# A change to a kernel

A Trainium2 kernel in raw Bass. Each change is traced through the code before it is run; then its result is given, and at the end why.

## The inputs

From the reference program:

~~~python
D_MODEL = 2048
BATCH = 1
SEQ = 256
DEPTH = 2
W_CONV = D_MODEL // 2
HEAD_DIM = 64
N_Q_HEADS = (D_MODEL // 2) // HEAD_DIM
N_KV_HEADS = N_Q_HEADS // 4
GQA_GROUP = N_Q_HEADS // N_KV_HEADS
W_ATT = N_Q_HEADS * HEAD_DIM
W_KV = N_KV_HEADS * HEAD_DIM
W_MIX = W_CONV + W_ATT
IN_SPLITS = [W_CONV, W_CONV, W_CONV, W_ATT, W_KV, W_KV, W_ATT]
W_IN = sum(IN_SPLITS)
CONV_WIDTH = 31
CONV_PAD = CONV_WIDTH // 2
WINDOW = 128
BLK = 128
NUM_BUCKETS = 32
MAX_DISTANCE = 128
PLE_DIM = 256
EPS = 1e-6
NEG = -1e30
N_MIXERS = 2
BLOCK = 128
NEG_INF = -1e30
RMS_EPS = 1e-6
FOX_HEAD_DIM = 64
FOX_HEADS = D_MODEL // FOX_HEAD_DIM
FOX_WIDTH = FOX_HEADS * FOX_HEAD_DIM
FOX_IN = 4 * FOX_WIDTH + FOX_HEADS
SWA_HEAD_DIM = 64
SWA_Q_HEADS = D_MODEL // SWA_HEAD_DIM
SWA_KV_HEADS = SWA_Q_HEADS // 8
SWA_GROUP = SWA_Q_HEADS // SWA_KV_HEADS
SWA_WINDOW = 128
SWA_WIDTH = SWA_Q_HEADS * SWA_HEAD_DIM
SWA_KV_WIDTH = SWA_KV_HEADS * SWA_HEAD_DIM
ROPE_THETA = 500000.0
def setup_inputs(seed=0):
    out = dict(first_inputs(seed))
    for name, value in second_inputs(seed + 1).items():
        if name != "x":
            out[name + "_2"] = value
    return out
def setup_inputs(seed=0):
    import zlib
    import numpy as np
    out = dict(_drawn_inputs(seed))
    spreads = {}
    factors = {'norm_g': 5.873,
     'conv_b': 4.519,
     'cln_g': 7.49,
     'cln_b': 8.0,
     'sink': 8.0,
     'pe_g': 4.456,
     'norm_g_2': 6.484,
     'swa_sinks_2': 35.066,
     'final_g_2': 7.501}
    for name, (base, spread) in spreads.items():
        noise = np.random.default_rng([zlib.crc32(name.encode()), seed]).standard_normal(out[name].shape)
        drawn = base * np.exp(spread * noise) if base else spread * noise
        out[name] = __import__('jax').numpy.asarray(drawn.astype(out[name].dtype))
    for name, factor in factors.items():
        out[name] = (out[name] * factor).astype(out[name].dtype)
    return out
~~~

## The kernel

This version passes the check below. Parts that the changes do not touch are left out, as marked.

~~~python
from contextlib import ExitStack, contextmanager
import numpy as np
import concourse.bass as bass
from concourse import mybir
F32 = mybir.dt.float32
F32R = mybir.dt.float32r
ALU = mybir.AluOpType
ACT = mybir.ActivationFunctionType
AX = mybir.AxisListType
P = 128
S = 256
D = 2048
KT = D // P
NB = S // P
CH = 512
CT = CH // P
RING = 4
PK = 2
PIECES = KT // PK
AHEAD = 3
HD = 64
GH = CH // HD
QSCALE = float(HD) ** -0.5
EPS = 1e-6
NEG = -1e30
WC = 1024
CC = WC // P
TAPS = 31
# ... lines 29 to 36 stand in the diff
FH = 32
C_VAL, C_GLU, C_Z, C_Q, C_KV, C_GATE = 0, 2, 4, 6, 8, 9
# ... lines 39 to 58 left out
    def inc(self, name, by=1):
        self.n[name] = self.n.get(name, 0) + by
        self.latest = name
        return self.sems[name], by
    def dma(self, name):
        self.n[name] = self.n.get(name, 0) + 16
        return self.sems[name], 16
    def again(self, name, back=0):
# ... lines 67 to 73 left out
    def see(self, name, by=1):
        self.skip(name, by)
        return self.again(name)
    def own(self):
        return self.again(self.latest)
    def skip(self, name, by=1):
        self.n[name] = self.n.get(name, 0) + by
    @contextmanager
    def loop(self, eng, name, turns):
        before = dict(self.n)
# ... lines 84 to 97 left out
def row_to_partitions(ap, n):
    return bass.AP(tensor=ap.tensor, offset=ap.offset, ap=[[0, n]] + [list(d) for d in ap.ap])
def two_blocks(nc, x, p, norm_g, w_in, conv_w, conv_b, cln_g, cln_b, sink, rel_bias, w_out, w_pe, pe_g,
               w_pg, final_g, norm_g_2, fox_w_in_2, fox_b_f_2, fox_w_out_2, swa_w_in_2, swa_sinks_2,
               swa_w_out_2, final_g_2, ident_c, tri_c, onehot_c, band_c, masks_c, rope_c, rot_c, out):
    depth = w_in.shape[0]
    per_layer = 11 + 4 + 4 + 4
    with ExitStack() as ctx:
        def sb(name, shape, dt=F32):
# ... lines 107 to 121 left out
        gate = sb("gate", [CT, S])
# ... lines 123 to 125 left out
        cacc = sb("cacc", [CC, S])
# ... lines 127 to 129 left out
        ident = sb("ident", [P])
        ones = sb("ones", [P])
# ... lines 132 to 137 left out
        gains = sb("gains", [8, KT])
        both_gains = sb("both_gains", [KT])
        cw = sb("cw", [CC, depth, TAPS])
        cvec = sb("cvec", [3, depth, CC])
        sinks = sb("sinks", [depth * 16 + 32])
# ... lines 143 to 145 left out
        es = sb("es", [GH, NB])
# ... lines 147 to 156 left out
        onehot, relt, band = kk[0:32, 0, :], kk[0:16, 1, :], v[0:16, 0, :]
        relb = v[0:32, 1, 0:16]
        z = [b[:, :, :].rearrange("p a (j s) -> p (a j) s", s=S) for b in (v, kk)]
        vec_rows = cacc[:, 0, 0:P]
        cvec_rows = cacc[0:3 * depth * CC, 1, 0:P]
        conv_rows = cacc[0:depth * TAPS, 2:6, :].rearrange("p a b -> p (a b)")
        G = [bank("g0", 2), bank("g1", 2)]
        SB = bank("scores")
        TB = bank("weights_t")
        OB = bank("att_out")
        MB = bank("misc")
# ... lines 168 to 170 left out
        ck_d = nc.dram_tensor("ck_scratch", [FH, S], F32, kind="Internal").ap()
# ... lines 172 to 196 left out
        sin_, sout = rows(swa_w_in_2[0]), rows(swa_w_out_2[0])
        ORDER = (None, None, None, None, C_KV, C_Q, C_Q + 1, C_GATE, C_GATE + 1, C_Z, C_Z + 1)
        ATT_HALF, CONV_HALF = (4, 5, 6, 7), (0, 1, 2, 3)
# ... lines 200 to 205 stand in the diff
            t = Tally(sems, PER)
            piece = [0]
            def load(src):
# ... lines 209 to 213 left out
                dst = stage[:, slot, 0:int(np.prod(src.shape[1:]))]
# ... lines 215 to 220 left out
            def chunk(w, col, order=INORDER, before=None):
                for n, i in enumerate(order):
                    if before and n in before:
                        before[n]()
                    load(w(PK * i, PK * i + PK, col))
# ... lines 226 to 228 left out
            def x_part(g):
                def go():
                    cols = slice(g * CH, (g + 1) * CH)
# ... lines 232 to 237 stand in the diff
                                     ap=[[1, P], [REL, GH], [1, CM]])
                    sp.dma_start(cm[:, :, :], sp_src).then_inc(*t.dma("bias_in"))
                def bias0():
                    sp.wait_ge(*t.again("rel_out"))
                    sp.sem_inc(sems["waited"], 1)
                    sp.wait_ge(*t.again("maxed"))
                    sp.sem_inc(sems["waited"], 1)
                    bias(0)
                def bias1():
                    sp.wait_ge(*t.see("maxed"))
                    sp.sem_inc(sems["waited"], 1)
                    bias(1)
                wi = lambda a, b, c: win[:, l, a:b, c * CH:(c + 1) * CH]
                vg = win[:, l, :, 0:2 * WC].rearrange("p k (h n c) -> p k h n c", h=2, c=S)
# ... lines 252 to 258 stand in the diff
                        before = {4: bias1}
                    if n < 4:
# ... lines 261 to 301 left out
            def swa_keys(g):
# ... lines 303 to 308 left out
                sp.dma_start(v[:, :, 0:HD], v_d.rearrange("(b p) (g e) -> p g b e", p=P, e=HD)[:, g]).then_inc(*t.dma("keys_in"))
# ... lines 310 to 312 left out
            with t.loop(sp, "swa", 3) as g:
                chunk(wg_d, g, before={7: lambda: swa_keys(g)})
# ... lines 315 to 322 stand in the diff
                sp.dma_start(out[0, b * P:(b + 1) * P, :], u[:, b * D:(b + 1) * D]).then_inc(*t.dma("out_done"))
            sp.wait_ge(*t.again("out_done"))
            sp.sem_inc(sems["waited"], 1)
# ... lines 326 to 336 left out
        def _(pe):
            t = Tally(sems, PER)
            piece = [0]
            def gemm_piece(kind, acc, xh, xl, i, order, first, last, slots):
# ... lines 341 to 343 left out
                for n in range(PK):
# ... lines 345 to 355 left out
                    if kind in ("N", "KV"):
                        width = CH if kind == "N" else S
                        for b in range(NB):
                            for m, (w, xx) in enumerate(terms):
                                at = b * CH if kind == "N" else CH + b * S
# ... lines 361 to 367 left out
                    if slots:
# ... lines 369 to 383 stand in the diff
            def taken():
                pe.wait_ge(*t.again("gemm_free", 1))
            def stats(sums=1):
# ... lines 387 to 474 left out
            def turn_x(g):
                def go():
# ... lines 477 to 479 left out
                    for n in range(4):
                        dst = x_bank(g, n)
                        for b in range(NB):
                            k = 4 * g + n
                            mm = pe.transpose(dst[:, b * P:(b + 1) * P], u[:, b * D + k * P:b * D + (k + 1) * P], ident[:, :])
                    mm.then_inc(*t.inc("x_turned"))
# ... lines 486 to 500 stand in the diff
                mm.then_inc(*t.inc("vec_turned"))
                t.skip("vec_done")
                pe.matmul(SB[0:16, :], relb, onehot, start=True, stop=True).then_inc(*t.inc("rel_ready"))
                t.skip("rel_bias_done")
            pe.wait_ge(*t.see("ident_in", 16))
# ... lines 506 to 511 stand in the diff
                flip = l % 2
# ... lines 513 to 546 left out
                def values1(g):
                    return lambda j, kb: v[:, kb, (2 * g + j // 4) * HD:(2 * g + j // 4 + 1) * HD]
                def keys_there():
# ... lines 550 to 572 stand in the diff
                for c in range(4):
                    chunk("T", A, (p1, p0)[c % 2], ready=c == 0)
                t.skip("h_new", 4)
            A, B = XY if depth % 2 == 0 else XY[::-1]
# ... lines 577 to 635 left out
            swa_values = lambda j, kb: v[:, kb, 0:HD]
# ... lines 637 to 639 left out
            chunk("T", A, 1, work={2: [stats()], 6: [spread_rs()], 10: [turn_keys]})
            with t.loop(pe, "swa", 3):
# ... lines 642 to 649 stand in the diff
                    stats()()
# ... lines 651 to 664 left out
        def _(dve):
            t = Tally(sems, PER)
            def split():
                if not t.loops and t.n["w_split"] >= RING + TOTAL:
                    return
                slot = t.n["w_split"] % RING
                dve.wait_ge(*t.see("w_rounded"))
                dve.tensor_tensor(w_lo[:, slot, :], stage[:, slot, :], w_hi[:, slot, :].bitcast(F32), ALU.subtract).then_inc(*t.inc("w_split"))
            def chunk(hooks=None, pieces=PIECES):
                for i in range(pieces):
                    split()
                    for step in (hooks or {}).get(i, ()):
                        step()
            def evac(parity, how, pieces=PIECES):
                def go():
                    dve.wait_ge(*t.see("gemm_done", pieces))
                    dve.wait_ge(*t.again("gemm_free"))
                    how(g4(parity))
                return go
            def scaled(dst, k=1.0):
                def how(g):
                    dve.wait_ge(*t.own())
                    dve.scalar_tensor_tensor(out=dst, in0=g, scalar=k, in1=spread(rs[:, 0:S], 0, CT),
                                                op0=ALU.mult, op1=ALU.mult).then_inc(*t.inc("gemm_free"))
                return how
# ... lines 690 to 695 left out
                        dve.tensor_scalar(v[:, b, 0:S], g[:, 2 + b, :], rs[:, S + b:S + b + 1], None, ALU.mult).then_inc(*t.inc("gemm_free" if b else "dve_step"))
                return how
            def var():
                def go():
                    dve.wait_ge(*t.see("stat_done"))
                    dve.wait_ge(*t.own())
                    dve.tensor_scalar(rs[:, S:], MB[:, 0:NB], 1.0 / D, EPS, ALU.mult, ALU.add).then_inc(*t.inc("var_ready"))
# ... lines 703 to 713 left out
                    dve.tensor_tensor(s_[:, 0:2, :], s_[:, 0:2, :], s_[:, 2:4, :], ALU.add).then_inc(*t.inc("dve_step"))
# ... lines 715 to 718 left out
                        dve.tensor_tensor(s_[:, 0, :], s_[:, 0, :], s_[:, 1, :], ALU.add).then_inc(*t.inc("dve_step"))
# ... lines 720 to 723 left out
                def go():
                    for k in range(4 * g, 4 * g + 4):
                        dve.wait_ge(*t.see("x_rounded"))
                        dve.scalar_tensor_tensor(out=dst[1][:, k, :], in0=h[:, k, :], scalar=gain(k),
                                                 in1=dst[0][:, k, :].bitcast(F32), op0=ALU.mult,
                                                 op1=ALU.subtract).then_inc(*t.inc("operand_ready" if k % 4 == 3 else "dve_step"))
# ... lines 730 to 753 left out
                    dve.tensor_tensor(top[:, :, :], mx[:, :, :], s8, ALU.max).then_inc(*t.inc("dve_step"))
                    dve.wait_ge(*t.own())
                    dve.tensor_scalar(nbias[:, :, :], top[:, :, :], -1.0, None, ALU.mult).then_inc(*t.inc("dve_step"))
# ... lines 757 to 765 left out
                        dve.tensor_tensor(d, d, es[:, 4 * lot:4 * lot + 4, :], ALU.add).then_inc(*t.inc("dve_step"))
# ... lines 767 to 783 left out
            def low_of(src, dst_hi, dst_lo):
                def go():
                    dve.wait_ge(*t.see("y_rounded"))
                    dve.tensor_tensor(dst_lo, src, dst_hi.bitcast(F32), ALU.subtract).then_inc(*t.inc("operand_ready"))
                return go
            def x_new(g):
                def go():
# ... lines 791 to 793 left out
                    else:
                        for n, src in enumerate((SB, TB)):
                            k = 4 * g + 2 * n
                            dve.tensor_copy(h[:, k:k + 2, :], src[:, :].rearrange("p (j s) -> p j s", j=2)).then_inc(
                                *t.inc("h_new" if n else "dve_step"))
# ... lines 799 to 809 stand in the diff
                return lambda k: both_gains[:, k:k + 1] if n == 4 else gains[:, n, k:k + 1]
# ... lines 811 to 826 stand in the diff
                def val_glu(n):
                    def how(g):
# ... lines 829 to 834 left out
                def glu_mul(n):
# ... lines 836 to 851 left out
                def taps(first, n):
                    def go():
                        for m in range(first, first + n):
# ... lines 855 to 857 left out
                            src = glu[:, c, k:k + S]
                            if k == 0:
                                dve.tensor_scalar(cacc[:, c, :], src, cw[:, c, l, 0:1], cvec[:, 0, l, c:c + 1],
                                                  ALU.mult, ALU.add).then_inc(*t.inc("dve_step"))
                            else:
                                dve.wait_ge(*t.again("dve_step", 1))
                                dve.scalar_tensor_tensor(out=cacc[:, c, :], in0=src, scalar=cw[:, c, l, k:k + 1],
                                                         in1=cacc[:, c, :], op0=ALU.mult, op1=ALU.add).then_inc(*t.inc("dve_step"))
                            if m == 2 * TAPS - 1:
# ... lines 867 to 878 stand in the diff
                    dve.tensor_tensor(pe_lo[:, :, :], MB[:, :].rearrange("p (k s) -> p k s", k=2),
# ... lines 880 to 912 stand in the diff
                    if s == 0:
# ... lines 914 to 918 left out
                def ln_total():
# ... lines 920 to 922 left out
                        dve.tensor_tensor(sq[:, 0:n, :], sq[:, 0:n, :], sq[:, n:2 * n, :], ALU.add).then_inc(*t.inc("dve_step"))
                        dve.wait_ge(*t.own())
                    dve.tensor_tensor(mean[:, :], sq[:, 0, :], sq[:, 1, :], ALU.add).then_inc(*t.inc("ln_sum"))
# ... lines 926 to 940 left out
                    dve.tensor_tensor(d, d, z[s], ALU.mult).then_inc(*t.inc("conv_gated"))
                def conv_low(s):
                    low_of(cacc[:, 4 * s:4 * s + 4, :], b_hi_[:, 4 * s:4 * s + 4, :], b_lo_[:, 4 * s:4 * s + 4, :])()
                def halves(f):
                    return [lambda: f(0), lambda: f(1)]
                def add_h(parity, g):
                    def how(acc):
                        dve.wait_ge(*t.own())
                        d = h[:, 4 * g:4 * g + 4, :]
                        dve.tensor_tensor(d, d, acc, ALU.add).then_inc(*t.inc("gemm_free"))
                    return evac(parity, how, HP)
                def h_low(g):
                    return low_of(h[:, 4 * g:4 * g + 4, :], a_hi_[:, 4 * g:4 * g + 4, :], a_lo_[:, 4 * g:4 * g + 4, :])
                def e_gain(g):
                    def go():
                        dve.wait_ge(*t.own())
                        for k in range(4 * g, 4 * g + 4):
                            dve.scalar_tensor_tensor(out=ue[:, k, :], in0=ue[:, k, :], scalar=gains[:, 2 + l, k:k + 1],
# ... lines 959 to 968 stand in the diff
                chunk({0: [take_rs, add_h(p1, 2)], 1: [h_low(2)], 2: [e_gain(0)], 3: [e_gain(1)]}, HP)
                def add_e(g):
                    def go():
                        t.skip("gemm_done", PIECES)
                        dve.wait_ge(*t.see("gemm_free"))
                        dve.wait_ge(*t.own())
                        dve.tensor_tensor(gate[:, :, :], gate[:, :, :], ue[:, 4 * g:4 * g + 4, :], ALU.mult).then_inc(*t.inc("dve_step"))
# ... lines 976 to 988 left out
                def go():
                    for k in range(4 * g, 4 * g + 4):
                        dve.scalar_tensor_tensor(out=h[:, k, :], in0=h[:, k, :], scalar=gains[:, 4, k:k + 1], in1=rs2[:, 0:S],
                                                 op0=ALU.mult, op1=ALU.mult).then_inc(*t.inc("dve_step"))
# ... lines 993 to 996 left out
                dve.tensor_scalar(rs2[:, S:], MB[:, 0:NB], 1.0 / D, EPS, ALU.mult, ALU.add).then_inc(*t.inc("dve_step"))
                dve.tensor_scalar(rs[:, S:], MB[:, NB:2 * NB], 1.0 / D, None, ALU.mult).then_inc(*t.inc("dve_step"))
# ... lines 999 to 1001 left out
                dve.tensor_tensor(rs[:, S:], rs[:, S:], mx[:, 0, :], ALU.mult).then_inc(*t.inc("dve_step"))
# ... lines 1003 to 1008 left out
                dve.tensor_copy(rs2[:, 0:S], MB[:, S:2 * S]).then_inc(*t.inc("dve_step"))
# ... lines 1010 to 1017 left out
                dve.tensor_tensor(lf_rows, OB[0:FH, 0:S], rs[0:FH, 0:S], ALU.mult).then_inc(*t.inc("dve_step"))
                dve.wait_ge(*t.see("consts2_in", 16 * 5))
                dve.wait_ge(*t.own())
                dve.tensor_scalar(lf_rows, lf_rows, bf, None, ALU.add).then_inc(*t.inc("dve_step"))
# ... lines 1022 to 1024 left out
                dve.tensor_scalar(lf_rows, lf_rows, 0.0, None, ALU.min).then_inc(*t.inc("dve_step"))
# ... lines 1026 to 1034 left out
                dve.tensor_copy(ck[:, :, 0, :], OB[:, 0:NB * FH].rearrange("p (b h) -> p b h", b=NB)).then_inc(*t.inc("dve_step"))
# ... lines 1036 to 1038 left out
            def fox_attention(g):
# ... lines 1040 to 1047 left out
                    dve.tensor_tensor(top[:, :, :], mx[:, :, :], cq, ALU.add).then_inc(*t.inc("dve_step"))
# ... lines 1049 to 1052 left out
                hooks = {0: [evac(1, scaled(kk[:, :, :].rearrange("p a (b s) -> p (a b) s", b=2)))]}
# ... lines 1054 to 1059 left out
                       1: [gated, low_of(gate[:, :, :], B[0][:, part(g, CT), :], B[1][:, part(g, CT), :])]})
            with t.loop(dve, "fox", 3) as g:
# ... lines 1062 to 1073 stand in the diff
                    chunk(hooks)
                else:
# ... lines 1076 to 1085 left out
                    dve.tensor_tensor(x_, x_, spread(rope[:, 0, :], 0, n), ALU.mult).then_inc(*t.inc("dve_step"))
# ... lines 1087 to 1099 left out
            with t.loop(dve, "swa", 3) as g:
# ... lines 1101 to 1103 left out
                gated()
                low_of(gate[:, :, :], B[0][:, bass.ds(g * CT, CT), :], B[1][:, bass.ds(g * CT, CT), :])()
# ... lines 1106 to 1125 stand in the diff
            for b in range(NB):
                d = u[:, b * D:(b + 1) * D]
                dve.tensor_scalar(d, d, rs[:, S + b:S + b + 1], None, ALU.mult).then_inc(*t.inc("out_scaled"))
        @block.scalar
        def _(act):
            t = Tally(sems, PER)
            def fetch(dst, src, name):
                act.dma_start(dst, src).then_inc(*t.dma(name))
# ... lines 1134 to 1143 left out
            def chunk(hooks=None, pieces=PIECES):
                for i in range(pieces):
                    rounded()
                    for step in (hooks or {}).get(i, ()):
                        step()
            def f_(out, in_, func, name="act_step", **kw):
                return act.activation(out, in_, func, **kw).then_inc(*t.inc(name))
            def high(dst, g, gain):
                def go():
                    for k in range(4 * g, 4 * g + 4):
                        f_(dst[0][:, k, :], h[:, k, :], ACT.Copy, "x_rounded", scale=gain(k))
                return go
            def square(g, src, first=True):
                def go():
                    act.wait_ge(*t.again("ssq_done", 1))
                    f_((gate, turned)[g % 2][:, :, :], src[:, 4 * g:4 * g + 4, :], ACT.Square, "sq_done")
                    t.skip("ssq_done")
                return go
# ... lines 1162 to 1171 left out
            def gain_of(n):
                return lambda k: both_gains[:, k:k + 1] if n == 4 else gains[:, n, k:k + 1]
# ... lines 1174 to 1188 left out
            def copy_turned(kind, heads_):
                n = (4 if kind == "full" else 3) * P
                def go():
                    for j in heads_:
                        act.wait_ge(*t.see("pt_done"))
                        act.copy(pt[:, j % 2, 0:n], (TB, SB)[j % 2][:, 0:n]).then_inc(*t.inc("t_free"))
                return go
            def gate_silu(chunks):
                def go():
                    act.wait_ge(*t.see("gemm_free", chunks))
                    f_(gate[:, :, :], gate[:, :, :], ACT.Silu, "gate_act")
                return go
            def high_of(src, dst, event, n=1):
                def go():
# ... lines 1203 to 1231 stand in the diff
            rounded()
# ... lines 1233 to 1240 stand in the diff
                p0, p1 = l % 2, 1 - l % 2
                act.wait_ge(*t.again("att_done"))
                fetch(pt[:, :, 0:S], p[l, 0].rearrange("(b s) d -> s b d", s=P), "p_in")
                def glu_sig(n):
                    def go():
                        act.wait_ge(*t.see("gemm_free"))
                        d = gate[:, 2 * (n % 2):2 * (n % 2) + 2, :]
                        f_(d, d, ACT.Sigmoid, "gate_act")
                    return go
# ... lines 1250 to 1257 left out
                    def go():
                        act.wait_ge(*t.see("gemm_free"))
                        f_(z[s], z[s], ACT.Silu, "az_act")
                    return go
                def ln_squares(s):
                    def go():
                        act.wait_ge(*t.see("ln_centred"))
                        f_(glu[:, 4 * s:4 * s + 4, PAD:PAD + S], cacc[:, 4 * s:4 * s + 4, :], ACT.Square, "ln_sq")
                    return go
                def conv_silu(s):
                    def go():
                        act.wait_ge(*t.see("ln_scaled"))
                        for c in range(4 * s, 4 * s + 4):
                            f_(cacc[:, c, :], cacc[:, c, :], ACT.Silu, "conv_act" if c % 4 == 3 else "act_step",
                               scale=cvec[:, 1, l, c:c + 1], bias=cvec[:, 2, l, c:c + 1])
                    return go
                def take_e(c):
                    def go():
                        act.wait_ge(*t.see("gemm_done"))
                        act.wait_ge(*t.again("gemm_free"))
                        act.copy(ue[:, 4 * c:4 * c + 4, :], g4((p1, p0)[c % 2])).then_inc(*t.inc("gemm_free"))
                    return go
                chunk(tail)
                chunk({1: [glu_sig(0)]})
                chunk({0: [glu_sig(1)]})
# ... lines 1283 to 1305 stand in the diff
                def h_high(g):
                    return high_of(h[:, 4 * g:4 * g + 4, :], A[0][:, 4 * g:4 * g + 4, :], "gemm_free")
                def gate_sig(c):
                    src = g4((p1, p0)[c % 2])
# ... lines 1310 to 1373 left out
            with t.loop(act, "swa", 3) as g:
                chunk()
                chunk({0: [exps("swa", (0, 1, 2, 3))], 1: [exps("swa", (4, 5, 6, 7))], 3: [copy_turned("swa", (0, 1))],
                       4: [copy_turned("swa", (2, 3))], 5: [copy_turned("swa", (4, 5))], 6: [copy_turned("swa", (6, 7))],
                       7: [gate_silu(2)]})
# ... lines 1379 to 1394 stand in the diff
                            G[c % 2][:, :].rearrange("p (b d) -> p b d", b=NB)).then_inc(*t.inc("out_copied"))
        @block.gpsimd
        def _(pool):
            t = Tally(sems, PER)
            w = P // len(PRIMED)
            for i, (name, n) in enumerate(PRIMED.items()):
                end = P if name == "ones_set" else (i + 1) * w
# ... lines 1402 to 1438 left out
    ident = np.eye(P, dtype=f32)
# ... lines 1440 to 1446 left out
    onehot = ((np.arange(buckets)[:, None] == bucket[None, :]) & inside[None, :]).astype(f32)
    band = np.broadcast_to(np.where(inside, 0.0, NEG).astype(f32), (16, REL)).copy()
    causal = np.where(n_[None, :] <= n_[:, None], 0.0, NEG).astype(f32)
# ... lines 1450 to 1463 left out
    return dict(ident=ident, tri=tri, onehot=onehot, band=band, masks=masks, rope=rope, rot=rot)
def kernel(**inputs):
# ... lines 1466 to 1470 left out
    for name, a in given:
        arrays[f"in_{name}_dram"] = a
        args.append(nc.dram_tensor(f"in_{name}_dram", a.shape, mybir.dt.from_np(a.dtype), kind="ExternalInput").ap())
    args.append(nc.dram_tensor("out_0_dram", (1, S, D), F32, kind="ExternalOutput").ap())
# ... lines 1475 to 1477 left out
~~~

## The check

Each version is built for the chip and then run in the instruction-level simulator with its race detector on. The run must end, and the outputs must be finite and agree with the reference within bounds. A version can fail by a data race, a semaphore race, a deadlock, NaN or inf, wrong values, a read of memory that it has not written, or a refusal by the build. The simulator fills memory that was never written with NaN and refuses most reads of bytes that still belong to an earlier tile.

## Change 1, to the kernel above

~~~diff
--- before.py
+++ after.py
@@ -29,8 +29,7 @@
 PAD = TAPS // 2
 SP_ = S + 2 * PAD
 NDVE = CC
-GAINS = 5
-CONSTS = 9
+CONSTS = 14
 REL = 512
 REL0 = S - 1
 CM = 3 * P
@@ -200,6 +199,7 @@
         HP = PIECES // 2
         LAYER_PIECES = 11 * PIECES + 4 + 8 * PIECES
         INORDER = tuple(range(PIECES))
+        EARLY, LATE = INORDER[:6], INORDER[6:]
         block = ctx.enter_context(nc.Block())
         @block.sync
         def _(sp):
@@ -232,6 +232,26 @@
                     sp.dma_start(u[:, :].rearrange("p (b d) -> p b d", b=NB)[:, :, cols],
                                  x[0].rearrange("(b p) d -> p b d", p=P)[:, :, cols]).then_inc(*t.dma(f"x_in{g}"))
                 return go
+            def fetch(dst, src):
+                sp.dma_start(dst, src).then_inc(*t.dma("consts_in"))
+            def consts():
+                L = lambda ap: ap.rearrange("l (k p) -> (l k) p", p=P)
+                one = lambda ap: ap.rearrange("(k p) -> k p", p=P)
+                at = depth * KT
+                for src in (L(pe_g), one(final_g), L(norm_g_2), one(final_g_2)):
+                    fetch(vec_rows[at:at + src.shape[0], :], src)
+                    at += src.shape[0]
+                for i, src in enumerate((conv_b, cln_g, cln_b)):
+                    n = depth * CC
+                    fetch(cvec_rows[i * n:(i + 1) * n, :], L(src))
+                taps = conv_w.rearrange("l k c -> (l k) c")
+                for rows_ in (slice(0, 32), slice(32, depth * TAPS)):
+                    fetch(conv_rows[rows_, :], taps[rows_, :])
+                fetch(relb, rel_bias)
+                fetch(onehot, onehot_c)
+                fetch(band, band_c)
+                fetch(sinks[:, 0:depth * 16], row_to_partitions(sink.rearrange("l h -> (l h)"), P))
+                fetch(sinks[:, depth * 16:], row_to_partitions(swa_sinks_2[0], P))
             for l in range(depth):
                 def bias(g):
                     sp_src = bass.AP(tensor=rel_d.tensor, offset=rel_d.offset + g * GH * REL,
@@ -252,7 +272,7 @@
                 for n, c in enumerate(ORDER):
                     before = None
                     if l == 0 and n == 0:
-                        before = {g: x_part(g) for g in range(4)}
+                        before = {g: x_part(g) for g in range(4)} | {4: consts}
                     if n == 4:
                         before = {0: bias0}
                     if n == 7:
@@ -315,8 +335,12 @@
                 chunk(wq_d, g + 1)
                 t.skip("att_done", GH)
             chunk(wg, 3, before={7: lambda: swa_keys(3)})
-            for c in range(4):
-                chunk(lambda a, b, c: sout[:, a:b, c * CH:(c + 1) * CH], c)
+            so = lambda a, b, c: sout[:, a:b, c * CH:(c + 1) * CH]
+            for order in (EARLY, LATE):
+                for c in range(2):
+                    chunk(so, c, order)
+            for c in range(2, 4):
+                chunk(so, c)
             for b in range(NB):
                 sp.wait_ge(*t.see("out_scaled"))
                 sp.sem_inc(sems["waited"], 1)
@@ -369,15 +393,16 @@
                         s = slots.pop(0)
                         for step in s:
                             step()
-            def chunk(kind, x_, parity, work=None, ready=False, order=INORDER, pieces=PIECES):
+            def chunk(kind, x_, parity, work=None, ready=False, order=INORDER, pieces=PIECES, begin=True, end=True):
                 xh, xl = x_
-                pe.wait_ge(*t.again("gemm_free", 1))
-                t.skip("gemm_free")
+                if begin:
+                    pe.wait_ge(*t.again("gemm_free", 1))
+                    t.skip("gemm_free")
                 work = work or {}
                 for n, i in enumerate(order[:pieces]):
                     if ready and n % 2 == 0:
                         pe.wait_ge(*t.see("operand_ready"))
-                    gemm_piece(kind, G[parity][:, :], xh, xl, n, i, n == 0, n == pieces - 1,
+                    gemm_piece(kind, G[parity][:, :], xh, xl, n, i, begin and n == 0, end and n == pieces - 1,
                                [work.get(2 * n, ()), work.get(2 * n + 1, ())])
             XY = ((a_hi, a_lo), (b_hi, b_lo))
             misc_reader = ["vec_done"]
@@ -486,15 +511,17 @@
                     t.skip("h_new")
                 return go
             def turn_gains():
-                pe.wait_ge(*t.see("gains_in", 16 * GAINS))
-                pe.transpose(MB[:, 0:P], vec_rows, ident[:, :]).then_inc(*t.inc("gains_turned"))
+                pe.wait_ge(*t.see("gains_in", 16))
+                n = depth * KT
+                pe.transpose(MB[:, 0:n], vec_rows[0:n, :], ident[0:n, :][:, 0:n]).then_inc(*t.inc("gains_turned"))
                 t.skip("gains_done")
             def turn_consts():
                 pe.wait_ge(*t.see("consts_in", 16 * CONSTS))
                 pe.wait_ge(*t.again("gains_done"))
                 pe.wait_ge(*t.again("h_new"))
+                pe.transpose(MB[:, 0:P], vec_rows, ident[:, :])
                 n = cvec_rows.shape[0]
-                pe.transpose(MB[:, 0:n], cvec_rows, ident[0:n, :][:, 0:n])
+                pe.transpose(MB[:, P:P + n], cvec_rows, ident[0:n, :][:, 0:n])
                 n = depth * TAPS
                 for c in range(CC):
                     mm = pe.transpose(OB[:, c * n:(c + 1) * n], conv_rows[:, c * P:(c + 1) * P], ident[0:n, :][:, 0:n])
@@ -506,6 +533,7 @@
             turn_x(0)()
             turn_gains()
             turn_x(1)()
+            turn_x(2)()
             pe.wait_ge(*t.again("ones_set"))
             for l in range(depth):
                 A, B = (XY, XY[::-1])[l % 2]
@@ -550,23 +578,23 @@
                     taken()
                     pe.wait_ge(*t.see("keys_swapped", 32))
                 p0, p1 = flip, 1 - flip
-                chunk("T", A, p0, ready=True, work={13: [stats()]} | ({0: [turn_x(2)], 3: [turn_x(3)], 11: [turn_consts]} if l == 0 else {}))
-                chunk("T", A, p1, work={1: [spread_rs()]})
+                chunk("T", A, p0, ready=True, work={15: [stats()]} | ({1: [turn_x(3)], 10: [turn_consts]} if l == 0 else {}))
+                chunk("T", A, p1, work={3: [spread_rs()]})
                 chunk("T", A, p0)
                 chunk("T", A, p1, work={2: [turn_p]})
                 chunk("KV", A, p0)
                 chunk("T", A, p1)
                 chunk("T", A, p0, work=score_slots("full", keys1(0), 3, 3, keys_there))
-                chunk("T", A, p1, work=heads("full", values1(0), 6))
+                chunk("T", A, p1, work=heads("full", values1(0), 4))
                 chunk("T", A, p0, work=score_slots("full", keys1(1), 3, 3, taken))
-                chunk("T", A, p1, work=heads("full", values1(1), 6))
+                chunk("T", A, p1, work=heads("full", values1(1), 4))
                 chunk("T", A, p0)
                 pe.wait_ge(*t.again("p_split"))
                 for c in range(4):
                     chunk("T", (pe_hi, pe_lo), (p1, p0)[c % 2], pieces=1)
                 for c in range(4):
                     chunk("T", B, (p1, p0)[c % 2], ready=c == 0, order=ATT_HALF, pieces=HP,
-                          work={2: {2: [ln_sum(0)]}, 3: {1: [ln_sum(1)], 5: [ln_spread]}}.get(c))
+                          work={1: {1: [ln_sum(0)]}, 2: {1: [ln_sum(1)], 5: [ln_spread]}}.get(c))
                 for c in range(4):
                     chunk("T", B, (p1, p0)[c % 2], ready=c == 0, order=CONV_HALF, pieces=HP,
                           work={1: [stats()], 6: [spread_rs()]} if c == 2 else None)
@@ -642,8 +670,13 @@
                 chunk("T", A, 0, work={4: [turn_q]} | swa_scores(8))
                 chunk("T", A, 1, work=heads("causal", swa_values, 6))
             chunk("T", A, 0, work={4: [turn_q]} | swa_scores(8))
-            for c in range(4):
-                chunk("T", B, (c + 1) % 2, ready=c == 0, work=heads("causal", swa_values, 3) if c == 0 else None)
+            work = heads("causal", swa_values, 5)
+            chunk("T", B, 1, ready=True, order=EARLY, pieces=6, end=False, work=work)
+            chunk("T", B, 0, order=EARLY, pieces=6, end=False, work={k - 12: s for k, s in work.items()})
+            chunk("T", B, 1, ready=True, order=LATE, pieces=2, begin=False)
+            chunk("T", B, 0, order=LATE, pieces=2, begin=False)
+            for c in range(2, 4):
+                chunk("T", B, (c + 1) % 2)
             pe.wait_ge(*t.again("gemm_free"))
             for c in range(4):
                 if c == 3:
@@ -799,11 +832,13 @@
                 return go
             def consts():
                 dve.wait_ge(*t.see("vec_turned"))
-                dve.tensor_copy(cvec[:, :, :, :], MB[:, 0:3 * depth * CC].rearrange("p (a l c) -> p a l c", a=3, l=depth)).then_inc(*t.inc("dve_step"))
+                dve.tensor_copy(gains[:, depth:, :], MB[:, depth * KT:P].rearrange("p (a k) -> p a k", k=KT)).then_inc(*t.inc("dve_step"))
+                dve.tensor_copy(cvec[:, :, :, :], MB[:, P:P + 3 * depth * CC].rearrange("p (a l c) -> p a l c", a=3, l=depth)).then_inc(*t.inc("dve_step"))
                 dve.tensor_copy(cw[:, :, :, :], OB[:, 0:CC * depth * TAPS].rearrange("p (c l k) -> p c l k", c=CC, l=depth)).then_inc(*t.inc("vec_done"))
                 dve.wait_ge(*t.see("rel_ready"))
                 dve.wait_ge(*t.see("consts_in", 16 * CONSTS))
                 dve.tensor_tensor(relt, SB[0:16, :], band, ALU.add).then_inc(*t.inc("rel_bias_done"))
+                dve.wait_ge(*t.own())
                 dve.tensor_tensor(both_gains[:, :], gains[:, 4, :], gains[:, 5, :], ALU.mult).then_inc(*t.inc("dve_step"))
                 t.skip("glu_zeroed")
             def gain_of(n):
@@ -811,16 +846,16 @@
             XY = ((a_hi, a_lo), (b_hi, b_lo))
             x_new(0)()
             dve.wait_ge(*t.see("gains_turned"))
-            dve.tensor_copy(gains[:, :, :], MB[:, 0:P].rearrange("p (a k) -> p a k", k=KT)).then_inc(*t.inc("gains_done"))
-            dve.wait_ge(*t.own())
+            dve.tensor_copy(gains[:, 0:depth, :], MB[:, 0:depth * KT].rearrange("p (a k) -> p a k", k=KT)).then_inc(*t.inc("gains_done"))
+            split()
+            dve.wait_ge(*t.again("gains_done"))
+            low(XY[0], 0, gain_of(0))()
             x_new(1)()
-            low(XY[0], 0, gain_of(0))()
-            split()
             split()
             low(XY[0], 1, gain_of(0))()
             split()
-            tail = {0: [x_new(2)], 1: [x_new(3), low(XY[0], 2, gain_of(0))], 2: [low(XY[0], 3, gain_of(0)), add_squares(0)],
-                    3: [add_squares(1)], 4: [add_squares(2)], 5: [add_squares(3)], 6: [consts]}
+            tail = {0: [x_new(2)], 1: [low(XY[0], 2, gain_of(0))], 2: [x_new(3)], 3: [low(XY[0], 3, gain_of(0))],
+                    4: [add_squares(0)], 5: [consts, add_squares(1)], 6: [add_squares(2), add_squares(3)]}
             for l in range(depth):
                 (a_hi_, a_lo_), (b_hi_, b_lo_) = (XY, XY[::-1])[l % 2]
                 p0, p1 = l % 2, 1 - l % 2
@@ -867,12 +902,14 @@
                                 ln_add(i)
                     return go
                 spent = [0]
-                def conv_chunk(hooks, counts, pieces=PIECES):
+                def conv_chunk(hooks, counts, pieces=PIECES, after=None):
                     hooks = {k: list(s) for k, s in hooks.items()}
                     for i, n in enumerate(counts):
                         n = min(n, CC * TAPS - spent[0])
                         hooks.setdefault(i, []).append(taps(spent[0], n))
                         spent[0] += n
+                    for i, steps in (after or {}).items():
+                        hooks.setdefault(i, []).extend(steps)
                     chunk(hooks, pieces)
                 def p_low():
                     dve.wait_ge(*t.see("p_rounded"))
@@ -880,33 +917,34 @@
                                          pe_hi[:, :, :].bitcast(F32), ALU.subtract).then_inc(*t.inc("p_split"))
                 tail.setdefault(7, []).append(var())
                 chunk(tail)
-                conv_chunk({1: [lambda: dve.wait_ge(*t.again("glu_zeroed")), take_rs, evac(p0, val_glu(0))], 3: [glu_mul(0)]},
-                           (0, 0, 0, 4, 4, 4, 4, 4))
-                STEADY = (2, 4, 3, 4, 4, 4, 4, 4)
+                conv_chunk({2: [lambda: dve.wait_ge(*t.again("glu_zeroed")), take_rs, evac(p0, val_glu(0))], 3: [glu_mul(0)]},
+                           (0, 0, 0, 3, 4, 4, 4, 4))
+                STEADY = (2, 4, 3, 4, 4, 4, 4, 3)
                 conv_chunk({0: [evac(p1, val_glu(1))], 2: [glu_mul(1)]}, STEADY)
                 conv_chunk({0: [evac(p0, val_glu(2))], 2: [glu_mul(2)], 4: [p_low]}, STEADY)
                 conv_chunk({0: [evac(p1, val_glu(3))], 2: [glu_mul(3)]}, STEADY)
-                conv_chunk({0: [evac(p0, keys_values())]}, STEADY)
                 def q_in(parity):
                     return evac(parity, scaled(q[:, :, :], QSCALE))
                 def attention(g):
                     def bias_there():
                         dve.wait_ge(*t.see("bias_in", 16))
-                    hooks = {k: [] for k in (2, 3, 5, 6)}
+                    hooks = {}
                     for j in range(GH):
-                        hooks[(2, 3, 5, 6)[j // 2]].append(biased("full", j, bias_there))
-                    hooks[7] = [with_sink(sinks[:, l * 16 + g * GH:l * 16 + (g + 1) * GH])]
+                        hooks.setdefault((1, 2, 4, 5)[j // 2], []).append(biased("full", j, bias_there))
+                    hooks[6] = [with_sink(sinks[:, l * 16 + g * GH:l * 16 + (g + 1) * GH])]
                     return hooks
-                conv_chunk({0: [q_in(p1)]} | attention(0), (2, 3, 1, 1, 0, 0, 1, 3))
-                conv_chunk({0: [q_in(p0)], 1: [norms("full", 0)], 2: [norms("full", 1)]}, (2, 0, 0, 2, 3, 3, 3, 3))
-                conv_chunk({0: [evac(p1, scaled(gate[:, :, :]))], 1: [gated]} | attention(1)
-                           | {2: [low_of(gate[:, :, :], b_hi_[:, 8:12, :], b_lo_[:, 8:12, :]), biased("full", 0, lambda: dve.wait_ge(*t.see("bias_in", 16))), biased("full", 1)]},
-                           (0, 0, 0, 0, 1, 0, 1, 3))
-                conv_chunk({0: [evac(p0, scaled(gate[:, :, :]))], 1: [norms("full", 0)], 2: [norms("full", 1)]},
-                           (2, 0, 0, 2, 3, 3, 3, 3))
-                conv_chunk({0: [gated, low_of(gate[:, :, :], b_hi_[:, 12:16, :], b_lo_[:, 12:16, :]), evac(p1, scaled(z[0]))]},
-                           (1, 2, 3, 3, 3, 3, 3, 3))
-                conv_chunk({0: [evac(p0, scaled(z[1]))]}, (2, 3, 3, 3), 4)
+                def normed_heads():
+                    return {0: [norms("full", 0)], 1: [norms("full", 1)]}
+                def low_att(g):
+                    return low_of(gate[:, :, :], b_hi_[:, 8 + 4 * g:12 + 4 * g, :], b_lo_[:, 8 + 4 * g:12 + 4 * g, :])
+                conv_chunk({0: [evac(p0, keys_values())]}, (2, 3, 3, 4, 4, 3, 3, 3), after={7: [q_in(p1)]})
+                conv_chunk(attention(0), (2, 0, 0, 3, 0, 0, 3, 3), after={7: [q_in(p0)]})
+                conv_chunk(normed_heads(), (0, 0, 4, 4, 4, 4, 4, 2))
+                conv_chunk({0: [evac(p1, scaled(gate[:, :, :]))]} | attention(1), (0, 0, 0, 4, 0, 0, 3, 4),
+                           after={1: [gated], 2: [low_att(0)]})
+                conv_chunk({0: [evac(p0, scaled(gate[:, :, :]))] + normed_heads()[0], 1: normed_heads()[1]}, (0, 0, 4, 4, 4, 4, 4, 2))
+                conv_chunk({0: [gated, low_att(1), evac(p1, scaled(z[0]))]}, (1, 3, 4, 4, 4, 4, 4, 4), after={7: [evac(p0, scaled(z[1]))]})
+                conv_chunk({}, (2, 3, 3, 3), 4)
                 t.skip("gemm_done", 4)
                 t.skip("gemm_free", 4)
                 def centre(s):
@@ -959,10 +997,10 @@
                                                         in1=rs[:, 0:S], op0=ALU.mult, op1=ALU.mult).then_inc(*t.inc("dve_step"))
                     return go
                 conv_chunk({}, (4, 4, 4, 4), HP)
-                conv_chunk({0: [add_h(p1, 0)]}, (4, 4, 4, 4), HP)
-                assert spent[0] == CC * TAPS
-                chunk({0: [add_h(p0, 1)], 1: halves(centre), 3: [ln_total]}, HP)
-                chunk({0: [add_h(p1, 2), ln_var], 2: halves(ln_scale), 3: halves(conv_gate) + halves(conv_low)}, HP)
+                assert spent[0] == CC * TAPS, spent
+                chunk({0: [add_h(p1, 0)], 1: halves(centre), 3: [ln_total]}, HP)
+                chunk({0: [add_h(p0, 1), ln_var], 2: halves(ln_scale)}, HP)
+                chunk({0: [add_h(p1, 2)], 1: halves(conv_gate), 2: halves(conv_low)}, HP)
                 chunk({0: [add_h(p0, 3)], 1: [add_squares(0)], 2: [add_squares(1)]}, HP)
                 chunk({0: [add_h(p1, 0)], 1: [h_low(0)], 2: [add_squares(2)], 3: [add_squares(3)]}, HP)
                 chunk({0: [add_h(p0, 1)], 1: [h_low(1)], 2: [var()]}, HP)
@@ -1062,12 +1100,12 @@
                 fox_attention(g)
                 chunk({0: [evac(0, scaled(q[:, :, :], QSCALE))]})
             fox_attention(3)
-            def add_h2(parity, g):
+            def add_h2(parity, g, pieces=PIECES):
                 def how(acc):
                     dve.wait_ge(*t.own())
                     d = h[:, 4 * g:4 * g + 4, :]
                     dve.tensor_tensor(d, d, acc, ALU.add).then_inc(*t.inc("gemm_free"))
-                return evac(parity, how)
+                return evac(parity, how, pieces)
             for g in range(4):
                 hooks = {0: [add_h2(g % 2, g)], 1: [low(A, g, gain_of(6))], 2: [add_squares(g)]}
                 if g < 3:
@@ -1106,20 +1144,17 @@
             chunk(swa_scores())
             with_sink(swa_sinks(3))()
             chunk({0: [evac(0, scaled(gate[:, :, :]))], 1: [norms("swa", 0)], 2: [norms("swa", 1)],
-                   5: [gated, low_of(gate[:, :, :], B[0][:, 12:16, :], B[1][:, 12:16, :])]})
+                   7: [gated, low_of(gate[:, :, :], B[0][:, 12:16, :], B[1][:, 12:16, :])]})
             def final_gain(g):
                 def go():
                     for k in range(4 * g, 4 * g + 4):
                         dve.tensor_scalar(h[:, k, :], h[:, k, :], gains[:, 7, k:k + 1], None, ALU.mult).then_inc(*t.inc("h_new" if k % 4 == 3 else "dve_step"))
                 return go
-            for g in range(4):
-                hooks = {0: [add_h2((g + 1) % 2, g)], 2: [add_squares(g)], 3: [final_gain(g)]}
-                if g < 3:
-                    chunk(hooks)
-                else:
-                    for k in (0, 2, 3):
-                        for step in hooks[k]:
-                            step()
+            chunk({6: [add_h2(1, 0, 14)]})
+            chunk({0: [add_h2(0, 1, 2)], 1: [add_squares(0)], 2: [final_gain(0)], 3: [add_squares(1)], 4: [final_gain(1)]})
+            chunk({0: [add_h2(1, 2)], 2: [add_squares(2)], 3: [final_gain(2)]})
+            for step in (add_h2(0, 3), add_squares(3), final_gain(3)):
+                step()
             var()()
             dve.wait_ge(*t.see("rs_ready"))
             dve.wait_ge(*t.see("out_copied", 4))
@@ -1203,29 +1238,16 @@
                     act.wait_ge(*t.see(event, n))
                     act.copy(dst, src).then_inc(*t.inc("y_rounded"))
                 return go
-            L = lambda ap: ap.rearrange("l (k p) -> (l k) p", p=P)
-            one = lambda ap: ap.rearrange("(k p) -> k p", p=P)
             fetch(ident[:, :], ident_c, "ident_in")
-            at = 0
-            for src in (L(norm_g), L(pe_g), one(final_g), L(norm_g_2), one(final_g_2)):
-                fetch(vec_rows[at:at + src.shape[0], :], src, "gains_in")
-                at += src.shape[0]
-            assert at == P
-            for i, src in enumerate((conv_b, cln_g, cln_b)):
-                n = depth * CC
-                fetch(cvec_rows[i * n:(i + 1) * n, :], L(src), "consts_in")
-            fetch(conv_rows, conv_w.rearrange("l k c -> (l k) c"), "consts_in")
-            fetch(relb, rel_bias, "consts_in")
-            fetch(onehot, onehot_c, "consts_in")
-            fetch(band, band_c, "consts_in")
-            fetch(sinks[:, 0:depth * 16], row_to_partitions(sink.rearrange("l h -> (l h)"), P), "consts_in")
-            fetch(sinks[:, depth * 16:], row_to_partitions(swa_sinks_2[0], P), "consts_in")
+            fetch(vec_rows[0:depth * KT, :], norm_g.rearrange("l (k p) -> (l k) p", p=P), "gains_in")
             def h_wait():
                 act.wait_ge(*t.see("h_new"))
+            act.wait_ge(*t.again("ones_set"))
+            f_(es[:, 0, 0:1], ones[:, 0:1], ACT.Copy)
+            rounded()
             h_wait()
             act.wait_ge(*t.see("gains_done"))
             high(XY[0], 0, gain_of(0))()
-            rounded()
             rounded()
             h_wait()
             high(XY[0], 1, gain_of(0))()
@@ -1233,8 +1255,8 @@
             def rel_table():
                 act.wait_ge(*t.see("rel_bias_done"))
                 fetch(rel_d, relt, "rel_out")
-            tail = {0: [h_wait, high(XY[0], 2, gain_of(0))], 1: [h_wait, high(XY[0], 3, gain_of(0)), square(0, h)],
-                    2: [square(1, h)], 3: [square(2, h)], 4: [square(3, h)], 6: [rel_table]}
+            tail = {0: [h_wait, high(XY[0], 2, gain_of(0))], 2: [h_wait, high(XY[0], 3, gain_of(0))], 3: [square(0, h)],
+                    4: [square(1, h)], 5: [square(2, h)], 6: [square(3, h)], 7: [rel_table]}
             for l in range(depth):
                 B = XY[1 - l % 2]
                 A = XY[l % 2]
@@ -1283,23 +1305,20 @@
                 chunk({0: [glu_sig(2)], 3: [p_high]})
                 chunk({0: [glu_sig(3)]})
                 chunk({0: [swap_keys]})
-                chunk({7: [exps("full", (0, 1))]})
-                chunk({0: [exps("full", (2, 3, 4, 5))], 1: [exps("full", (6, 7))],
-                       3: [copy_turned("full", (0, 1))], 4: [copy_turned("full", (2, 3))],
-                       5: [copy_turned("full", (4, 5))], 6: [copy_turned("full", (6, 7))]})
+                turns = {2: [copy_turned("full", (0, 1))], 3: [copy_turned("full", (2, 3))],
+                         4: [copy_turned("full", (4, 5))], 5: [copy_turned("full", (6, 7))]}
+                chunk({6: [exps("full", (0, 1))], 7: [exps("full", (2, 3))]})
+                chunk({0: [exps("full", (4, 5, 6, 7))]} | turns)
                 chunk({0: [gate_silu(3)], 1: [high_of(gate[:, :, :], B[0][:, 8:12, :], "mb_free")],
-                       7: [exps("full", (0, 1))]})
-                chunk({0: [exps("full", (2, 3, 4, 5))], 1: [exps("full", (6, 7))],
-                       3: [copy_turned("full", (0, 1))], 4: [copy_turned("full", (2, 3))],
-                       5: [copy_turned("full", (4, 5))], 6: [copy_turned("full", (6, 7)), gate_silu(1)]})
+                       6: [exps("full", (0, 1))], 7: [exps("full", (2, 3))]})
+                chunk({0: [exps("full", (4, 5, 6, 7))]} | turns | {6: [gate_silu(1)]})
                 chunk({0: [high_of(gate[:, :, :], B[0][:, 12:16, :], "mb_free"), az_silu(0)]})
                 t.skip("gemm_done", 11 * PIECES)
                 chunk({0: [az_silu(1)], 1: [take_e(0)], 2: [take_e(1)], 3: [take_e(2)]}, 4)
                 chunk({0: [take_e(3)]}, HP)
-                chunk(pieces=HP)
                 chunk({1: [ln_squares(0), ln_squares(1)]}, HP)
-                chunk({2: [conv_silu(0), conv_silu(1)],
-                       3: [high_of(cacc[:, 0:4, :], B[0][:, 0:4, :], "conv_gated"),
+                chunk({2: [conv_silu(0), conv_silu(1)]}, HP)
+                chunk({1: [high_of(cacc[:, 0:4, :], B[0][:, 0:4, :], "conv_gated"),
                            high_of(cacc[:, 4:8, :], B[0][:, 4:8, :], "conv_gated")]}, HP)
                 t.skip("gemm_free", 4)
                 t.skip("gemm_done", 4 * PIECES)
@@ -1379,16 +1398,18 @@
                 high_of(gate[:, :, :], B[0][:, bass.ds(g * CT, CT), :], "mb_free")()
             chunk()
             chunk({0: [exps("swa", (0, 1, 2, 3))], 1: [exps("swa", (4, 5, 6, 7))],
-                   2: [copy_turned("swa", (0, 1))], 3: [copy_turned("swa", (2, 3))],
-                   4: [copy_turned("swa", (4, 5)), gate_silu(2)],
-                   5: [copy_turned("swa", (6, 7)), high_of(gate[:, :, :], B[0][:, 12:16, :], "mb_free")]})
-            for g in range(4):
-                steps = [lambda: act.wait_ge(*t.see("gemm_free")), square(g, h)]
-                if g < 3:
-                    chunk({0: steps})
-                else:
-                    for step in steps:
-                        step()
+                   3: [copy_turned("swa", (0, 1))], 4: [copy_turned("swa", (2, 3))],
+                   5: [copy_turned("swa", (4, 5)), gate_silu(2)],
+                   6: [copy_turned("swa", (6, 7))], 7: [high_of(gate[:, :, :], B[0][:, 12:16, :], "mb_free")]})
+            def h_square(g):
+                def go():
+                    act.wait_ge(*t.see("gemm_free"))
+                    square(g, h)()
+                return go
+            chunk()
+            chunk({0: [h_square(0)], 1: [h_square(1)]})
+            chunk({0: [h_square(2)]})
+            h_square(3)()
             for c in range(4):
                 act.wait_ge(*t.see("out_turned"))
                 act.copy(u[:, :].rearrange("p (b d) -> p b d", b=NB)[:, :, c * CH:(c + 1) * CH],
~~~

### Trace

1. Hunks in diff order.
 - `CONSTS` goes from 9 to 14, and `GAINS` goes away.
 - `EARLY`/`LATE` split eight pieces into 6 and 2.
 - SP gets `consts()`: DMAs into `vec_rows`, `cvec_rows`, `conv_rows`, `relb`, `onehot`, `band` and `sinks`, run before load 4 of the first chunk.
 - The last SP projection loads columns 0 and 1 in the order EARLY, EARLY, LATE, LATE.
 - PE `chunk` gains `begin`/`end`. `turn_gains` covers 32 rows; `turn_consts` turns all of `vec_rows` into `MB[:, 0:P]` and `cvec_rows` after it.
 - PE: `turn_x(2)` moves before the loop; slots of `turn_x(3)`, `turn_consts`, `stats`, `spread_rs`, `heads` and `ln_sum` move; the last projection is split.
 - DVE: `consts` also copies gains; the prologue and `tail` are reordered; conv hooks and tap counts change, with the first evacuation moved from hook 1 to hook 2; `add_h2` takes `pieces`; the last chunks change.
 - ACT: constant DMAs removed, a small Copy into `es` added, `rounded()` moved, `tail` and attention hooks changed, the end rewritten.

2. Counts for the constants. SP's `fetch` runs 4 (gain vectors) + 3 (`conv_b, cln_g, cln_b`) + 2 (taps) + 3 (`relb`, `onehot`, `band`) + 2 (`sinks`) = 14, equal to `CONSTS`. Rows: `norm_g` takes 0:32 from ACT; `pe_g` 32:64, `final_g` 64:80, `norm_g_2` 80:112, `final_g_2` 112:128. `gains_in` is now one DMA and its wait is 16. `turn_gains` reads only rows 0:32, disjoint from rows still arriving. `turn_consts` waits for all 14 before it reads all 128 rows. This closes.

3. PSUM. `MB` holds 128 + 48 = 176 columns, and `OB` 8 × 62 = 496; both fit 512 fp32. `turn_consts` waits `t.again("gains_done")`, so the earlier `MB` contents have been copied. On DVE, the copy of `gains[:, depth:, :]` precedes the instruction that raises `vec_done`. `both_gains` reads rows 4 and 5 after the added `dve.wait_ge(*t.own())`. This closes too.

4. Tap total, because of the build-time assert on 248. First conv chunk: 3+4+4+4+4 = 19. Three STEADY chunks of 28 give 103. The KV chunk adds 25 (128), attention 11 (139), normed heads 22 (161), attention 11 (172), normed heads 22 (194), then 28 (222), 11 (233) and 16, clipped to 15 by `min`. The total is 248, so the assert holds.

5. The added ACT Copy reads `ones[:, 0:1]` after `t.again("ones_set")`, the same wait PE uses before reading `ones`. It writes `es`, which is next used much later by attention. Both operands are fp32 in SBUF, legal for ScalarE. No fault is visible here.

6. Prologue lead. DVE: `x_new(0)`, gains copy, `split()`, low 0, `x_new(1)`, `split()`, low 1, `split()`: three splits, pieces 0 to 2. ACT: the added `rounded()`, high 0, one `rounded()`, high 1, then the unchanged `rounded()` after the hunk: three, pieces 0 to 2. Both `chunk` functions begin each turn with the piece work and only then run the hooks. So in turn i of the first chunk ACT rounds piece 3+i and DVE splits piece 3+i; in the second chunk the piece is 11+i. Neither leads the other.

7. First chunk, `tail`. DVE hook 0 `x_new(2)` pairs with ACT hook 0; DVE hook 2 `x_new(3)` needs `turn_x(3)` at PE slot 1 in piece 0, and that needs nothing later than `x_new(1)` among the printed events. ACT hook 2 `h_wait` follows `rounded` of piece 5, which DVE's split in turn 2 needs; so DVE gets through. DVE hook 5 `consts` waits for `vec_turned`, issued by PE at slot 10 (piece 5), whose split was done in DVE turn 2 and whose operands come from low 2 in hook 1. ACT `square(2)` at hook 5 needs `add_squares(0)`, DVE hook 4; `square(3)` at 6 needs `add_squares(1)`, DVE hook 5. `stats` at slot 15 needs DVE hook 6, which precedes `var()` at 7. No cycle.

8. Second chunk. Does the moved evacuation still precede what ACT needs? DVE now has `conv_chunk({2: [..., take_rs, evac(p0, val_glu(0))], 3: [glu_mul(0)]}`. ACT is unchanged: `chunk({1: [glu_sig(0)]})`, and `glu_sig` begins `act.wait_ge(*t.see("gemm_free"))`.
 - ACT turn 0 rounds piece 11, turn 1 rounds piece 12 and then runs `glu_sig(0)`, which waits for the first `gemm_free` beyond the primed count.
 - That increment belongs to the first evacuation, `val_glu(0)`. No earlier printed step on DVE raises `gemm_free`, and PE only skips it in its tally.
 - DVE turn 0 splits 11, turn 1 splits 12 with no evacuation any more, turn 2 first calls `split()` for piece 13: `dve.wait_ge(*t.see("w_rounded"))`.
 - Piece 13 is rounded in ACT turn 2, behind `glu_sig(0)` on ACT's own queue. The Trainium skill's PSUM page calls the ScalarE and VectorE queues strict FIFO, so neither waiting queue can pull later work forward.
 - ACT waits for DVE's hook 2; DVE's turn 2 waits for ACT's turn 2. That is a cycle.

9. Can something break it? The `w_rounded` wait is per piece, since each `split` calls `t.see("w_rounded")` once, so it cannot be met early. The bodies of `rounded` and `val_glu` are left out, but both sides call once per piece. Before the change DVE evacuated in hook 1, after split 12, whose rounding precedes `glu_sig(0)`; this worked with equal leads. Other printed pairs keep the DVE hook no later than ACT's: `val_glu(1)` 0 and `glu_sig(1)` 0, `ln_scale` 2 and `conv_silu` 2, `conv_gate` 1 and its `high_of` 1. Only the first GLU pair is reversed, by one turn. The cycle stands.

10. Remaining places. In the final projection the DVE hook-6 evacuation waits 14 `gemm_done`: 6 + 6 + 2 = 14, the end of column 0's LATE part. The next takes 2. SP's loads come in that same order. `{k - 12: ...}` leaves negative keys, never looked up. `h_square(0)` on ACT is in the second of these chunks, after DVE's evacuation in the first. No fault shows, and these lines come long after step 8.

11. Weighing. Data placement, counts and the assert close. The reversed pair in layer 0's second chunk occurs on every schedule: ACT stands at `gemm_free` while DVE stands at `w_rounded` for piece 13, and PE and SP then starve behind the weight ring. The forecast is a hang.

Verdict before the run: it deadlocks (chance of passing: 6 in 100).

### Result

The version deadlocked.

~~~text
DeadlockException: Deadlock detected!
simulate(): machine quiescent with 54 timeline(s) still parked — deadlock:
  core 0 I-139: parked on SemWait { wait: SyncWait { sync_type: semaphore, id: 101, ant_name: Some("w_split"), wait_mode: sem_ge_imm, wait_value: Some(18), wait_reg: None }, receive_overhead_ns: 0 }
  core 0 I-15103: parked on SemWait { wait: SyncWait { sync_type: semaphore, id: 100, ant_name: Some("w_rounded"), wait_mode: sem_ge_imm, wait_value: Some(14), wait_reg: None }, receive_overhead_ns: 7 }
  core 0 I-18733: parked on SemWait { wait: SyncWait { sync_type: semaphore, id: 103, ant_name: Some("gemm_free"), wait_mode: sem_ge_imm, wait_value: Some(3), wait_reg: None }, receive_overhead_ns: 8 }
  core 0 I-20997: parked on SemWait { wait: SyncWait { sync_type: semaphore, id: 140, ant_name: Some("ln_used"), wait_mode: sem_ge_imm, wait_value: Some(1), wait_reg: None }, receive_overhead_ns: 35 }
[cut]
~~~

## Trying a fix

Step 8 found this fault. The `w_rounded` wait for 14 is the DVE split of piece 13; the `gemm_free` wait for 3 is `glu_sig(0)`, one beyond the two primed counts. The message is cut. A repair must put `glu_sig(0)` in hook 2, keeping the change's evacuation place.

~~~diff
--- before.py
+++ after.py
@@ -1301,5 +1301,5 @@
                     return go
                 chunk(tail)
-                chunk({1: [glu_sig(0)]})
+                chunk({2: [glu_sig(0)]})
                 chunk({0: [glu_sig(1)]})
                 chunk({0: [glu_sig(2)], 3: [p_high]})
~~~

ACT now rounds piece 13 before it waits for `gemm_free`, so DVE can split that piece and evacuate in hook 2. `glu_mul(0)` stays in hook 3, behind the rounding of piece 14, which follows the sigmoid. No count or space total moves. The other printed hook pairs hold their order. The main risk is a hidden fault in the earlier attention hooks, since `score_slots` is left out; passing remains likelier. Chance of passing: 77 in 100.

The patched version passed the check.

The run confirms that `glu_sig(0)` in hook 2 cures the cycle; the patched version was not run on a chip. The change's evacuation place stays, and ACT's sigmoid comes one turn later. "A repair must put `glu_sig(0)` in hook 2" is too strong: `take_rs, evac(p0, val_glu(0))` back in hook 1 would also break the cycle. "the two primed counts" rests on left-out lines. The regrouped attention hooks passed, but no run tested them alone.

## Why change 1 failed

The deciding rule is program order within each engine's queue: a wait holds back all piece work written after it. It comes from the code's `chunk` loops and the Trainium skill's PSUM page, which calls the ScalarE and VectorE queues strict FIFO. Before the change the evacuation in hook 1 followed only a split whose rounding stood ahead of `glu_sig(0)`. A chip would hang too (not run).

The trace in hindsight. Step 8 decided it, on the counts of step 6. Steps 8 and 9 rest on the left-out bodies of `rounded` and `val_glu`; the parked values support the per-piece count, and the passing patch supports the reversed pair as the cause. The tap total of 248 recounts correctly, and the build got past that assert. The failing run did not reach the late projection of step 10; the patched version keeps those lines and completes in the simulator.

To carry over. When a hook moves to a later turn on one of two engines that run the same piece loop, check that the other engine's wait on that hook does not stand before piece work which the moved turn needs first.
